# A change to a kernel

A Trainium2 kernel in raw Bass. Each change is traced through the code before it is run; then its result is given, and at the end why.

## The inputs

From the reference program:

~~~python
D_MODEL = 1024
BATCH = 1
SEQ = 2048
DEPTH = 1
DEC_BATCH = 8
DEC_SEQ = 1
PAST_LEN = 16384
PAGE_SIZE = 128
D_MIX = D_MODEL
W_A = D_MIX // 2
W_B = D_MIX - W_A
CHUNK = 128
H_A = 4
P_A = W_A // H_A
GROUP_B = 16
G_B = W_B // GROUP_B
N_STATE = 64
D_IN = 2 * W_A + W_B
N_EXPERTS = 16
N_EXPERT_GROUPS = 4
EXPERTS_PER_GROUP = N_EXPERTS // N_EXPERT_GROUPS
TOP_K = 2
D_FF_EXPERT = D_MODEL // 4
DEEPNORM_ALPHA = (2 * DEPTH) ** 0.25
DEEPNORM_BETA = (8 * DEPTH) ** -0.25
LN_EPS = 1e-5
DT_MIN = 1e-3
DT_MAX = 1e-1
kernel_name = "hymba_gmlp_s5_sharedrouter_moe_step"
~~~

The reference program's inputs, by name, type and shape:

~~~text
x_prompt: float32 [1, 2048, 1024]
x_sample: float32 [8, 1, 1024]
state_ssm_re: float32 [1, 8, 32, 64]
state_ssm_im: float32 [1, 8, 32, 64]
w_in: float32 [1, 1024, 1536]
w_out: float32 [1, 1024, 1024]
ln_v_g: float32 [1, 512]
ln_v_b: float32 [1, 512]
w_s: float32 [1, 4, 128, 128]
b_s: float32 [1, 4, 128]
ssm_a_re: float32 [1, 32, 64]
ssm_a_im: float32 [1, 32, 64]
ssm_log_dt: float32 [1, 32]
ssm_b_re: float32 [1, 32, 64, 16]
ssm_b_im: float32 [1, 32, 64, 16]
ssm_c_re: float32 [1, 32, 16, 64]
ssm_c_im: float32 [1, 32, 16, 64]
ssm_d: float32 [1, 32, 16]
w_glu: float32 [1, 32, 16, 16]
b_glu: float32 [1, 32, 16]
ln1_g: float32 [1, 1024]
ln1_b: float32 [1, 1024]
ln2_g: float32 [1, 1024]
ln2_b: float32 [1, 1024]
w_router: float32 [1024, 16]
router_bias: float32 [16]
w_gate: float32 [1, 16, 1024, 256]
w_up: float32 [1, 16, 1024, 256]
w_down: float32 [1, 16, 256, 1024]
~~~

## The kernel

This version passes the check below. Parts that the changes do not touch are left out, as marked.

~~~python
from contextlib import ExitStack, contextmanager
import concourse.bass as bass
from concourse import mybir
P = 128
F32 = mybir.dt.float32
I32 = mybir.dt.int32
U32 = mybir.dt.uint32
ACT = mybir.ActivationFunctionType
ALU = mybir.AluOpType
AX = mybir.AxisListType.X
D = 1024
KD = D // P
SEQ = 2048
NS = 8
WA = 512
FT = WA // P
HA = 4
G, Q, N = 32, 16, 64
PAIRS = G // 2
L = 16
HALF = L // 2
K = SEQ // L
SUP = 512
NSUP = SEQ // SUP
KS = SUP // L
# ... lines 26 to 46 left out
class Chain:
# ... lines 48 to 61 left out
        self.before, self.per = self.n, per
        self.base, self.n = i * per + self.before, 0
    def leave(self, times):
        assert self.n == self.per, f"{self.n} steps an iteration, not {self.per}"
        self.base, self.n = None, self.before + times * self.per
# ... lines 67 to 69 left out
def hybrid_step(nc, a, o):
    ctx = ExitStack()
    with ctx, nc.allow_non_contiguous_dma(reason="small parameters are laid out by state"):
        KB = 1024
# ... lines 74 to 97 left out
        ident = sb("ident", [P, P])
        ya = sb("ya", [P, FT, SEQ])
# ... lines 100 to 102 left out
        cb_re, cb_im = sb("cb_re", [P, PAIRS, 2, Q]), sb("cb_im", [P, PAIRS, 2, Q])
        k_lag = sb("k_lag", [P, 2, WA])
        xts = sb("xts", [P, KD, NS])
        mixs = sb("mixs", [NS, 2, WA])
# ... lines 107 to 110 left out
        w_xs = sb("w_xs", [P, KD, WA], where=pa)
        xt = sb("xt", [P, KD, SEQ], where=pa)
        pb = Place(nc, base + 80 * KB)
        w_u = sb("w_u", [P, KD, WA], where=pb)
        xin = sb("xin", [P, 4, D], where=pb)
        ust = sb("ust", [P, 4, L, KS], where=pb)
        v_re, v_im = sb("v_re", [P, 4, L, Q], where=pb), sb("v_im", [P, 4, L, Q], where=pb)
        q_mat = sb("q_mat", [P, 2, 2, L, Q], where=pb)
        s_mat = sb("s_mat", [P, 2, 4 * P], where=pb)
# ... lines 120 to 122 left out
        craw = s_mat[:, 0, :].rearrange("p (m t n) -> p m t n", m=2, t=2)
# ... lines 124 to 128 left out
        tv = sb("tv", [P, 4, L * Q], where=pb)
        tq = sb("tq", [P, 4, L * Q], where=pb)
        d_row = sb("d_row", [P, G, Q], where=pb)
        with phase() as ph:
            tp = [ph.enter_context(nc.psum_tensor(f"tp{i}", [P, SUP], F32)) for i in range(2)]
            pxs = [ph.enter_context(nc.psum_tensor(f"pxs{i}", [P, SUP], F32)) for i in range(2)]
            pu = [ph.enter_context(nc.psum_tensor(f"pu{i}", [P, SUP], F32)) for i in range(2)]
            pst = ph.enter_context(nc.psum_tensor("pst", [P, 4 * P], F32))
            pkv = ph.enter_context(nc.psum_tensor("pkv", [P, 2, 2 * Q], F32))
            (id_zero, id_ready, w_xs_in, w_u_in, w_v_in, xs_in, prm_in, b_in, c_in, d_in,
             xt_act, xt_dve, xs_prod, u_prod, xs_out, u_out, c_turned, c_copied, st_prod,
             st_out, kv_prod, kv_out, v_ready, q_ready, par3, sin1, lam_ready, cq_ready, ust_ready,
             dch, ach, gch, xsT_prod, xsT_out, k_stored, d_masked, kz, us_prod, us_out) = sems("""id_zero id_ready w_xs_in w_u_in w_v_in
             xs_in prm_in b_in c_in d_in xt_act xt_dve xs_prod u_prod xs_out
             u_out c_turned c_copied st_prod st_out kv_prod kv_out v_ready q_ready par3 sin1 lam_ready
             cq_ready ust_ready dch ach gch xsT_prod xsT_out k_stored d_masked kz us_prod us_out""")
            load_x = [phase_sem(f"x_loaded{i}") for i in range(4)]
            turned = [phase_sem(f"tile_turned{i}") for i in range(4)]
            ust_stored = [phase_sem(f"ust_stored{i}") for i in range(4)]
            q_stored = [phase_sem(f"q_stored{i}") for i in range(2)]
            s_stored = [phase_sem(f"s_stored{i}") for i in range(2)]
# ... lines 150 to 153 left out
            def _(sp):
                for c in range(4):
                    sp.dma_start(xin[:, c, :], x_rows[c * P:(c + 1) * P, :]).then_inc(load_x[c], 16)
                    if c == 0:
                        sp.dma_start(w_xs[:], w_in[:, :, 2 * WA:3 * WA]).then_inc(w_xs_in, 16)
                sp.dma_start(w_u[:], w_in[:, :, 0:WA]).then_inc(w_u_in, 16)
                def stores(s):
                    for f in range(FT):
                        sp.wait_ge(xs_out, s * FT + f + 1)
                        sp.dma_start(u_dram[f * P:(f + 1) * P, :, bass.ds(s * KS, KS)], ust[:, f]).then_inc(ust_stored[f], 16)
                    for f in range(4):
                        sp.wait_ge(st_out, s * 4 + f + 1)
                        sp.dma_start(sq_dram[s * 4 + f, :, 0, :], s_mat[:, f % 2, :]).then_inc(s_stored[f % 2], 16)
                with sp.Fori(0, NSUP - 1) as s:
                    for c in range(4):
                        sp.wait_ge(turned[c], s + 1)
                        sp.dma_start(xin[:, c, :], x_rows[bass.ds((s * 4 + 4 + c) * P, P), :]).then_inc(load_x[c], 16)
                    stores(s)
                stores(NSUP - 1)
                sp.wait_ge(us_prod, 1)
                sp.dma_start(w_xs[:], w_in[:, :, WA:2 * WA]).then_inc(w_v_in, 16)
# ... lines 175 to 177 left out
                for h in range(2):
                    sp.dma_start(k_dram[h * P:(h + 1) * P, :], k_lag[:, h, :]).then_inc(k_stored, 16)
                sp.dma_start(k_dram[2 * P:, :], tv[0:(HALF - 1) * Q].rearrange("p a b -> p (a b)")[:, 0:WA]).then_inc(k_stored, 16)
                sp.wait_ge(k_stored, 64)
                sp.wait_ge(w_v_in, 16)
                for f in range(FT):
                    sp.wait_ge(ust_stored[f], NSUP * 16)
                for b in range(2):
                    sp.wait_ge(s_stored[b], PAIRS // 2 * 16)
                    sp.wait_ge(q_stored[b], PAIRS // 2 * 16)
            @block.gpsimd
            def _(gp):
                gp.memset(ident[:], 0.0).then_inc(id_zero, 1)
                gp.wait_ge(id_zero, 1)
                gp.affine_select(out=ident[:], in_=ident[:], compare_op=ALU.not_equal, fill=1.0, base=0,
# ... lines 193 to 204 left out
                gp.wait_ge(cq_ready, 1)
                lag_re = p_re[:, 1:L + 1, :].rearrange("p d c -> p c d")
                lag_im = p_im[:, 1:L + 1, :].rearrange("p d c -> p c d")
                def q_pair(pair, b):
                    sh = [P, L, Q]
                    lr = lag_re[:, pair, :].unsqueeze(2).broadcast_to(sh)
                    li = lag_im[:, pair, :].unsqueeze(2).broadcast_to(sh)
                    cr = c_re[:, pair, :].unsqueeze(1).broadcast_to(sh)
                    cn = c_ni[:, pair, :].unsqueeze(1).broadcast_to(sh)
                    t = [tq[:, k, :].rearrange("p (d q) -> p d q", q=Q) for k in range(4)]
                    for k, (x, y) in enumerate([(cr, lr), (cn, li), (cn, lr), (cr, li)]):
# ... lines 216 to 224 left out
                with gp.Fori(0, PAIRS // 2 - 1) as i:
# ... lines 226 to 231 left out
                    ch.leave(PAIRS // 2 - 1)
            @block.scalar
            def _(act):
# ... lines 235 to 241 left out
                for m, name in enumerate(("ssm_c_re", "ssm_c_im")):
                    for t in range(2):
                        for h in range(2):
                            act.dma_start(craw[:, m, t, h * N:(h + 1) * N],
# ... lines 246 to 251 stand in the diff
                act.wait_ge(c_turned, 1)
                pc = pst[:, :].rearrange("p (m c) -> p m c", m=2)
                nc.scalar.copy(c_re[:].rearrange("p a b -> p (a b)"), pc[:, 0, :]).then_inc(c_copied, 1)
# ... lines 255 to 269 stand in the diff
            def _(dve):
# ... lines 271 to 276 stand in the diff
                def exp(out, x, k, r, whole):
                    ch(v.tensor_scalar(k, x, 1.4426950408889634, ROUND, ALU.mult, ALU.add))
                    ch(v.tensor_scalar(k, k, -ROUND, None, ALU.add))
                    ch(v.tensor_scalar(k, k, -126.0, 127.0, ALU.max, ALU.min))
# ... lines 281 to 299 left out
                for part in (TWO_PI_HI, TWO_PI_MID, TWO_PI_LO):
                    ch(v.scalar_tensor_tensor(ang, T[8], -part, ang, ALU.mult, ALU.add))
# ... lines 302 to 307 left out
                for part, pw in ((0, p_re), (1, p_im)):
                    ch.mark(v.tensor_tensor(pw[:, 1, :], T[4], unit[:, part, :], ALU.mult))
# ... lines 310 to 313 left out
                while have < L:
# ... lines 315 to 334 left out
                for k, (x, y) in enumerate([(nr, are), (ni, aim), (ni, are), (nr, aim)]):
# ... lines 336 to 345 left out
                for k, (x, y) in enumerate([(zr, braw[:, 0]), (zi, braw[:, 1]), (zr, braw[:, 1]), (zi, braw[:, 0])]):
# ... lines 347 to 353 left out
                for src, dst in ((c_re, cb_re), (c_ni, cb_im)):
# ... lines 355 to 357 left out
                v.memset(tm[:, 2, :], 0.0).then_inc(cq_ready, 1)
                def v_pair(pair, b):
                    sh = [P, L, Q]
                    lr, li = (x[:, pair, :].unsqueeze(2).broadcast_to(sh) for x in (lv_re, lv_im))
                    br, bi = (x[:, pair, :].unsqueeze(1).broadcast_to(sh) for x in (bb_re, bb_im))
                    t = [tv[:, k, :].rearrange("p (d q) -> p d q", q=Q) for k in range(4)]
                    for k, (x, y) in enumerate([(lr, br), (li, bi), (lr, bi), (li, br)]):
                        ch.mark(v.tensor_tensor(t[k], x, y, ALU.mult))
# ... lines 366 to 398 stand in the diff
                dve.wait_ge(kv_out, PAIRS)
                ch(v.tensor_tensor(k_lag[96:P, 1, :], k_lag[96:P, 1, :],
                                   d_row[96:P].rearrange("p g q -> p (g q)"), ALU.add))
                ch(v.memset(tv[:], 0.0))
                v.memset(tm[:, 2, :], 0.0).then_inc(kz, 1)
            @block.tensor
# ... lines 405 to 410 stand in the diff
                        mm = t.transpose(pst[:, (2 * m + h) * P:(2 * m + h + 1) * P], craw[:, m, h, :], ident[:])
                mm.then_inc(c_turned, 1)
                pe.wait_ge(xs_in, 16)
                for k in range(KD):
                    mm = t.transpose(tp[0][:, k * NS:(k + 1) * NS], xsin[:, k * P:(k + 1) * P], ident[0:NS, 0:NS])
# ... lines 416 to 468 stand in the diff
                        mm = t.matmul(banks[0][0:NS, :], xts[:, k, :], w[:, k, :], start=(k == 0), stop=(k == KD - 1))
                    mm.then_inc(us_prod, 1)
        pc = Place(nc, base + 80 * KB)
        cos_k, sin_k = sb("cos_k", [P, PAIRS, K], where=pc), sb("sin_k", [P, PAIRS, K], where=pc)
        us1 = sb("us1", [P, G, NS], where=Place(nc, Place.END - G * NS * 4))
        toep = sb("toep", [P, L, WA], where=pc)
        with phase() as ph:
# ... lines 476 to 481 left out
            vg = sb("vg", [P, 4, WA], where=pt)
            vn = sb("vn", [P, 4, WA], where=pt)
            wsr = vg[:, 3, :].rearrange("p (h m) -> p h m", h=HA)
            gt = k_lag
# ... lines 486 to 493 left out
            gs_row, bs8 = mixs[:, 1, :], sb("bs8", [NS, WA], where=pt)
            w00 = sb("w00", [NS, 2, HA], where=pt)
            pv = [ph.enter_context(nc.psum_tensor(f"pv{i}", [P, WA], F32)) for i in range(2)]
# ... lines 497 to 499 left out
            psv = ph.enter_context(nc.psum_tensor("psv", [NS, WA], F32))
# ... lines 501 to 509 left out
            def _(sp):
# ... lines 511 to 513 left out
                sp.dma_start(gs_row, bass.AP(tensor=a["ln_v_g"].tensor, offset=0, ap=[[0, NS], [1, WA]])).then_inc(smp_in, 16)
                sp.dma_start(bs8[:], bass.AP(tensor=a["ln_v_b"].tensor, offset=0, ap=[[0, NS], [1, WA]])).then_inc(smp_in, 16)
# ... lines 516 to 518 left out
                for j in range(L):
                    sp.dma_start(toep[:, j, :], k_dram[(L - 1 - j) * Q:(L - 1 - j) * Q + P, :]).then_inc(toep_in, 16)
# ... lines 521 to 523 left out
                sp.wait_ge(toep_in, L * 16)
# ... lines 525 to 546 left out
            def _(act):
                act.wait_ge(w_turned, 1)
                nc.scalar.copy(wst[:], pw[:, :, :]).then_inc(w_copied, 1)
                def gelus(i, first):
                    for b in range(4):
# ... lines 552 to 554 left out
                        nc.scalar.activation(vg[:, b, :], pv[b % 2][:, :], ACT.Gelu_apprx_tanh).then_inc(v_gelu, 1)
# ... lines 556 to 560 left out
                nc.scalar.activation(vg[0:NS, 0, :], psv[:, :], ACT.Gelu_apprx_tanh).then_inc(vs_gelu, 1)
            @block.vector
            def _(dve):
# ... lines 564 to 629 left out
                def gate_tile(c, b):
# ... lines 631 to 635 left out
                    part = ya[:, :, bass.ds(c * P, P)]
                    v.tensor_tensor(part, gt[:, b % 2, :].rearrange("p (h l) -> p h l", h=HA), part, ALU.mult).then_inc(gated, 1)
# ... lines 638 to 658 left out
                v.tensor_tensor(mixs[:, 0, :], gt[0:NS, 1, :], us[:, 0, :], ALU.mult).then_inc(mixa_set, 1)
                dve.wait_ge(w_turned, 2)
                v.tensor_copy(mixs_t[:, 0:FT, :], pmt[:, :].rearrange("p (f s) -> p f s", s=NS)).then_inc(mixa_set, 1)
# ... lines 662 to 697 left out
        yb = sb("yb", [P, FT, SEQ], where=Place(nc, base))
        w_out = sb("w_out", [P, KD, D], where=Place(nc, base + 32 * KB))
        w_out_in = nc.alloc_semaphore("w_out_in")
        with phase() as ph:
# ... lines 702 to 714 left out
            sg = sb("sg", [P, 2, SUP], where=ps_)
# ... lines 716 to 718 left out
            ys_row = sb("ys_row", [NS, WA], where=ps_)
# ... lines 720 to 722 left out
            wglu = sb("wglu", [P, FT, Q], where=pt)
            wbd = k_lag[:, 0, :].rearrange("p (f g q) -> p f g q", f=FT, g=8)
            bglu = sb("bglu", [P, FT], where=pt)
            d8 = k_lag[0:NS, 1, :]
            yts = sb("yts", [P, 2, FT, NS], where=pt)
            pst = [ph.enter_context(nc.psum_tensor(f"p_state{i}", [P, 2, P + NS], F32)) for i in range(2)]
            py = [[ph.enter_context(nc.psum_tensor(f"p_y{i}{g}", [P, 2, L, Q], F32)) for g in range(2)] for i in range(2)]
            ptr = [ph.enter_context(nc.psum_tensor(f"p_turn{i}", [P, 4, P], F32)) for i in range(2)]
            pgl = [py[1][g][:].rearrange("p g j q -> p (g j q)") for g in range(2)]
            (wg_in, wg_set, col_in, s_prod, y_prod, w_rot, h_set, bus_set, y_gelu, y_turned, yb_set,
             glu_prod, glu_sig, glu_set, cdch, h0_in, h0_turned, h0_set, hs_set, ys_prod, ys_set, ys_gelu, ys_turned,
             ys_copied, gs_prod, gs_sig, mix_set, st_turned, st_copied, out_stored, fin_set, fin_turned,
             fin_copied, v_zero) = sems("""wg_in wg_set c_col_in s_prod y_prod w_rot h_set bus_set
             y_gelu y_turned yb_set glu_prod glu_sig glu_set cdch h0_in h0_turned h0_set hs_set ys_prod ys_set ys_gelu
             ys_turned ys_copied gs_prod gs_sig mix_set st_turned st_copied out_stored fin_set fin_turned fin_copied
# ... lines 738 to 743 left out
            def _(sp):
                def u_view(pair, h, g):
                    return u_dram[bass.ds((pair * 2 + g) * Q, Q), h * HALF:(h + 1) * HALF, :].rearrange("q j k -> j q k")
                def load(pair, b):
                    for h in range(2):
                        for g in range(2):
                            sp.dma_start(umat[:, b, h, g, 0:K], u_view(pair, h, g)).then_inc(pair_in[b], 16)
                    sp.dma_start(umat[:, b, 1, :, K:K + NS], us1[:, bass.ds(pair * 2, 2), :]).then_inc(pair_in[b], 16)
                    sp.dma_start(sq[:, b], sq_dram[pair]).then_inc(pair_in[b], 16)
                for b in range(PS):
                    load(b, b)
                with sp.Fori(0, PAIRS // PS - 1) as i:
# ... lines 756 to 766 stand in the diff
                sp.wait_ge(st_copied, 8)
                sp.dma_start(o["re_sample"][0].rearrange("s g n -> s (g n)"), h_rows[:, 0, :]).then_inc(out_stored, 16)
                sp.dma_start(o["im_sample"][0].rearrange("s g n -> s (g n)"), h_rows[:, 1, :]).then_inc(out_stored, 16)
                sp.wait_ge(out_stored, 64)
            @block.gpsimd
            def _(gp):
                gp.dma_start(wglu[:], bass.AP(tensor=a["w_glu"].tensor, offset=0,
                             ap=[[Q, P], [P * Q, FT], [1, Q]])).then_inc(wg_in, 16)
                gp.dma_start(bglu[:], bass.AP(tensor=a["b_glu"].tensor, offset=0, ap=[[1, P], [P, FT]])).then_inc(col_in, 16)
                gp.dma_start(d8, bass.AP(tensor=a["ssm_d"].tensor, offset=0, ap=[[0, NS], [1, WA]])).then_inc(col_in, 16)
                gp.wait_ge(wg_in, 16)
                gp.tensor_copy(wbd, wglu[:].unsqueeze(2).broadcast_to([P, FT, 8, Q])).then_inc(wg_set, 1)
                gp.wait_ge(wg_set, 1)
                gp.affine_select(out=wbd, in_=wbd, compare_op=ALU.is_ge, fill=0.0, base=0,
                                 pattern=[[0, FT], [-Q, 8], [0, Q]], channel_multiplier=1).then_inc(wg_set, 1)
                gp.wait_ge(wg_set, 2)
                gp.affine_select(out=wbd, in_=wbd, compare_op=ALU.is_ge, fill=0.0, base=Q - 1,
                                 pattern=[[0, FT], [Q, 8], [0, Q]], channel_multiplier=-1).then_inc(wg_set, 1)
            @block.scalar
            def _(act):
                def quad(i):
                    for b in range(4):
                        act.wait_ge(y_prod, i * 4 + b + 1)
                        for g in range(2):
                            nc.scalar.activation(ytok[:, :, 2 * b + g, :], py[b % 2][g][:, 0],
                                                 ACT.Gelu_apprx_tanh).then_inc(y_gelu, 1)
                    for j in range(4):
                        act.wait_ge(y_turned, i * 4 + j + 1)
                        nc.scalar.copy(yb[:, i, :].rearrange("p (k j) -> p j k", j=L)[:, 4 * j:4 * j + 4, :],
# ... lines 796 to 811 stand in the diff
                                         bias=bglu[:, f:f + 1]).then_inc(gs_sig, 1)
            @block.vector
            def _(dve):
                v = nc.vector
# ... lines 816 to 819 left out
                def scan_pair(pair, b, first):
                    dve.wait_ge(s_prod, pair + 1)
                    c, s = cos_k[:, pair, :], sin_k[:, pair, :]
                    sr, si = pst[b][:, 0, 0:K], pst[b][:, 1, 0:K]
                    t = [rot[:, k, :] for k in range(8)]
                    for k, (x, y) in enumerate([(c, sr), (s, si), (c, si), (s, sr)]):
                        ch.mark(v.tensor_tensor(t[k], x, y, ALU.mult))
                    v.tensor_copy(bus[:, :, pair, :], pst[b][:, :, K:K + NS]).then_inc(bus_set, 1)
# ... lines 828 to 831 left out
                    dve.wait_ge(w_rot, pair + 1)
                    decay = r16[:, pair:pair + 1] if isinstance(pair, int) else r16[:, bass.ds(pair, 1)]
# ... lines 834 to 837 left out
                    for k, (x, y) in enumerate([(c, t[6]), (s, t[7]), (c, t[7]), (s, t[6])]):
                        ch.mark(v.tensor_tensor(t[k], x, y, ALU.mult))
                    ch.settle()
                    if not first:
                        dve.wait_ge(y_prod, pair - 1)
# ... lines 843 to 845 left out
                    dve.wait_ge(h_set, pair + 1)
                    fp = fin[:, :, pair:pair + 1] if isinstance(pair, int) else fin[:, :, bass.ds(pair, 1)]
# ... lines 848 to 850 left out
                with dve.Fori(1, PAIRS // 2) as i:
                    ch.enter(i - 1, 26)
                    for b in range(2):
                        scan_pair(i * 2 + b, b, False)
                    ch.leave(PAIRS // 2 - 1)
# ... lines 856 to 861 stand in the diff
                              .rearrange("p (r c s) -> p r c s", r=2, c=PAIRS)).then_inc(h0_set, 1)
                dve.wait_ge(h0_set, 1)
                sh = [P, PAIRS, NS]
                lr, li = (x[:, 1, :].unsqueeze(2).broadcast_to(sh) for x in (p_re, p_im))
                for k, (x, y) in enumerate([(lr, h0[:, 0]), (li, h0[:, 1]), (lr, h0[:, 1]), (li, h0[:, 0])]):
# ... lines 867 to 874 left out
                ch(v.tensor_tensor(ys_row[:], d8, us[:, 1, :], ALU.mult))
                dve.wait_ge(ys_prod, 1)
                v.tensor_tensor(ys_row[:], psy[:, :], ys_row[:], ALU.add).then_inc(ys_set, 1)
                for n in range(8):
# ... lines 879 to 888 stand in the diff
            def _(pe):
                t = nc.tensor
                def states(pair, slot, first, count):
                    b = slot % 2
                    pe.wait_ge(pair_in[slot], count * 96)
                    if not first:
                        pe.wait_ge(w_rot, pair - 1)
                        pe.wait_ge(bus_set, pair - 1)
                    for r in range(2):
                        for g in range(2):
                            lhs = [smat[:, slot, h, r, g * N:(g + 1) * N] for h in range(2)]
                            dst = pst[b][g * N:(g + 1) * N, r, :]
# ... lines 901 to 904 left out
                def outputs(pair, slot, first):
                    b = slot % 2
                    if not first:
                        pe.wait_ge(y_gelu, pair * 2 - 2)
                    for g in range(2):
                        dst = py[b][g][:, 0]
                        col = (pair * 2 + g) * Q
                        t.matmul(dst, umat[:, slot, 0, g, 0:K], toep[:, :, bass.ds(col, Q)], start=True, stop=False)
                        t.matmul(dst[:, HALF:L, :], umat[:, slot, 1, g, 0:K], toep[:, 0:HALF, bass.ds(col, Q)],
                                 start=False, stop=False)
                    pe.wait_ge(h_set, pair + 1)
# ... lines 916 to 920 left out
                    mm.then_inc(y_prod, 1)
                def quad(i, first, last):
                    for b in range(4):
                        if not (last and b == 3):
# ... lines 925 to 927 left out
                    for j in range(L):
                        if j % 4 == 0 and not (first and j < 8):
                            pe.wait_ge(yb_set, i * 4 + j // 4 - 1)
                        mm = t.transpose(ptr[j // 4 % 2][:, j % 4, :], ytok[:, j].rearrange("p g q -> p (g q)"), ident[:])
# ... lines 932 to 935 left out
                with pe.Fori(1, QUADS - 1) as i:
                    quad(i, False, False)
                quad(QUADS - 1, False, True)
                pe.wait_ge(fin_set, 1)
                pe.wait_ge(yb_set, 4 * QUADS)
# ... lines 941 to 946 stand in the diff
                    for c in range(PAIRS):
                        mm = t.transpose(flat[:, (r * PAIRS + c) * NS:(r * PAIRS + c + 1) * NS],
                                         h_rows[:, r, c * P:(c + 1) * P], ident[0:NS, 0:NS])
                mm.then_inc(h0_turned, 1)
                pe.wait_ge(hs_set, 2)
                for c in range(PAIRS):
                    dst = psy[:, c * 2 * Q:(c + 1) * 2 * Q]
                    t.matmul(dst, h0[:, 0, c, :], cb_re[:, c].rearrange("p h q -> p (h q)"), start=True, stop=False)
                    mm = t.matmul(dst, h0[:, 1, c, :], cb_im[:, c].rearrange("p h q -> p (h q)"), start=False, stop=True)
                mm.then_inc(ys_prod, 1)
                pe.wait_ge(fin_copied, 1)
                for n in range(8):
                    if n >= 2:
                        pe.wait_ge(st_copied, n - 1)
                    for c in range(4):
                        mm = t.transpose(ptr[n % 2][0:NS, c, :], h0[:, n // 4, (n % 4) * 4 + c, :], ident[:])
                    mm.then_inc(st_turned, 1)
                pe.wait_ge(ys_gelu, 1)
# ... lines 965 to 977 stand in the diff
                                  yts[:, 0, f, :], start=True, stop=True)
                mm.then_inc(gs_prod, 1)
        TILES = CH + 1
        late = Place(nc, base + 150 * KB)
        scores = sb("scores", [P, TILES, E], where=late)
        w_slots = sb("w_slots", [P, 4, 3 * KD * FF], where=Place(nc, base + 53 * KB))
        with phase() as ph:
# ... lines 985 to 989 left out
            x1t = sb("x1t", [P, 2, KD, P], where=pt)
            mixt = sb("mixt", [P, 2, KD, P], where=pt)
            g1_row, b1_row = sb("g1_row", [P, D], where=pt), sb("b1_row", [P, D], where=pt)
            w_r = sb("w_r", [P, KD, E], where=pt)
# ... lines 994 to 998 left out
            po = [[ph.enter_context(nc.psum_tensor(f"p_out{i}{n}", [P, SUP], F32)) for n in range(2)] for i in range(2)]
# ... lines 1000 to 1009 left out
            def _(sp):
# ... lines 1011 to 1021 left out
                with sp.Fori(0, CH // 2 - 1) as i:
                    for b in range(2):
                        sp.wait_ge(z_set, i * 4 + 2 * b + 2)
                        sp.dma_start(xres[:, b, :], a["x_prompt"][0, bass.ds((i * 2 + 2 + b) * P, P), :]).then_inc(xres_in[b], 16)
# ... lines 1026 to 1040 left out
            def _(gp):
# ... lines 1042 to 1044 left out
                def copies(c, b, first):
# ... lines 1046 to 1048 left out
                    gp.tensor_copy(mixt[:, b, 0:FT], ya[:, :, cols]).then_inc(mix_copied, 1)
                    gp.tensor_copy(mixt[:, b, FT:KD], yb[:, :, cols]).then_inc(mix_copied, 1)
# ... lines 1051 to 1063 left out
            def _(act):
                def tile(c, b, half, n=P):
# ... lines 1066 to 1072 left out
                    nc.scalar.copy(x1t[:, b, 0:4, 0:n], ptr[0][:, :, 0:n]).then_inc(x1t_act, 1)
# ... lines 1074 to 1088 left out
            def _(dve):
# ... lines 1090 to 1113 left out
                def turn(c, b, first=False, n=P):
                    dve.wait_ge(x1_turned, c + 1)
                    if not first:
                        dve.wait_ge(r_prod, c - 1)
                    v.tensor_copy(x1t[:, b, 4:8, 0:n], ptr[1][:, :, 0:n]).then_inc(x1t_dve, 1)
# ... lines 1119 to 1136 left out
            def _(pe):
# ... lines 1138 to 1147 left out
                def turn(c, b, first, n=P):
                    pe.wait_ge(x1_set, c + 1)
                    if not first:
                        pe.wait_ge(x1t_act, c)
                        pe.wait_ge(x1t_dve, c)
                    for k in range(KD):
                        mm = t.transpose(ptr[k // 4][:, k % 4, 0:n], x1[0:n, b, k * P:(k + 1) * P], ident[0:n, 0:n])
                    mm.then_inc(x1_turned, 1)
# ... lines 1156 to 1163 left out
                pe.wait_ge(w_out_in, 16)
# ... lines 1165 to 1195 left out
        with phase() as ph:
# ... lines 1197 to 1262 left out
            def _(gp):
# ... lines 1264 to 1284 left out
                def gather(i, b, first):
# ... lines 1286 to 1288 left out
                    gp.tensor_copy(gi[:, b:b + 1], g_idx[:, bass.ds(i, 1)]).then_inc(gi_set, 1)
# ... lines 1290 to 1293 left out
                def add(i, b, first):
                    if not first:
                        gp.wait_ge(added, i * 16)
                    gp.tensor_copy(si[:, b:b + 1], s_idx[:, bass.ds(i, 1)]).then_inc(si_set, 1)
# ... lines 1298 to 1317 left out
            def _(dve):
# ... lines 1319 to 1421 left out
                def turn(i, b):
                    dve.wait_ge(x_turned, i + 1)
                    v.tensor_copy(xgt[:, b, 4:8, :], pt_x[1][:, :, :]).then_inc(xt_dve, 1)
# ... lines 1425 to 1433 left out
                def result(i, b, first):
# ... lines 1435 to 1437 left out
                    v.tensor_copy(yo[:, b, SUP:D], pd[1][:, :]).then_inc(yo_dve, 1)
# ... lines 1439 to 1457 left out
            def _(act):
                def turn(i):
                    act.wait_ge(x_turned, i + 1)
                def turn_b(i, b):
                    act.wait_ge(x_turned, i + 1)
                    nc.scalar.copy(xgt[:, b, 0:4, :], pt_x[0][:, :, :]).then_inc(xt_act, 1)
# ... lines 1464 to 1472 left out
                def result(i, b, first):
# ... lines 1474 to 1476 left out
                    nc.scalar.copy(yo[:, b, 0:SUP], pd[0][:, :]).then_inc(yo_act, 1)
# ... lines 1478 to 1488 left out
            def _(pe):
# ... lines 1490 to 1508 left out
                def turn(i, b, first):
                    pe.wait_ge(xg_in[b], (i - b) * (16 // GS) + 16)
                    if not first:
                        pe.wait_ge(xt_act, i)
                        pe.wait_ge(xt_dve, i)
                    for k in range(KD):
                        mm = t.transpose(pt_x[k // 4][:, k % 4, :], xg[:, b, k:D:KD], ident[:])
                    mm.then_inc(x_turned, 1)
                def gate_up(i, b, first):
# ... lines 1518 to 1520 left out
                    pe.wait_ge(xt_act, i + 1)
                    pe.wait_ge(xt_dve, i + 1)
# ... lines 1523 to 1566 left out
        with phase() as ph:
# ... lines 1568 to 1581 left out
            def _(sp):
# ... lines 1583 to 1586 left out
                with sp.Fori(0, CH // SL - 1) as i:
                    for b in range(SL):
                        sp.wait_ge(out_set, i * SL + b + 1)
                        sp.dma_start(zi[:, b, :], acc_dram[bass.ds((i * SL + SL + b) * P, P), :]).then_inc(acc_in[b], 16)
# ... lines 1591 to 1593 left out
            def _(act):
                with act.Fori(0, CH // SL) as i:
                    for b in range(SL):
                        act.wait_ge(out_set, i * SL + b + 1)
                        act.dma_start(o["y_prompt"][0, bass.ds((i * SL + b) * P, P), :], zo[:, b, :]).then_inc(y_stored[b], 16)
# ... lines 1599 to 1614 left out
            def _(dve):
                v = nc.vector
                ch = Chain(dve, gdch)
                def norm(c, b, turn, n=P):
                    dve.wait_ge(acc_in[b], (turn + 1) * 16)
# ... lines 1620 to 1627 left out
                    if not (isinstance(turn, int) and turn == 0):
                        dve.wait_ge(y_stored[b], turn * 16)
# ... lines 1630 to 1656 left out
~~~

## The check

Each version is built for the chip and then run in the instruction-level simulator with its race detector on. The run must end, and the outputs must be finite and agree with the reference within bounds. A version can fail by a data race, a semaphore race, a deadlock, NaN or inf, wrong values, a read of memory that it has not written, or a refusal by the build. The simulator fills memory that was never written with NaN and refuses most reads of bytes that still belong to an earlier tile.

## Change 1, to the kernel above

~~~diff
--- before.py
+++ after.py
@@ -246,6 +246,16 @@
                                           bass.AP(tensor=a[name].tensor, offset=(t * 16 + h) * Q * N,
                                                   ap=[[2 * Q * N, 8], [N, Q], [1, N]])).then_inc(c_in, 16)
                 act.dma_start(xsin[:], a["x_sample"][:, 0, :]).then_inc(xs_in, 16)
+                def turned_x(s, c):
+                    act.wait_ge(turned[c], s + 1)
+                    nc.scalar.copy(xt[:, 0:4, bass.ds(s * SUP + c * P, P)],
+                                   tp[0][:, :].rearrange("p (k n) -> p k n", k=4)).then_inc(xt_act, 1)
+                def u_tile(s, f):
+                    act.wait_ge(u_prod, s * FT + f + 1)
+                    nc.scalar.activation(ya[:, f, bass.ds(s * SUP, SUP)], pu[f % 2][:, :],
+                                         ACT.Gelu_apprx_tanh).then_inc(u_out, 1)
+                for c in range(4):
+                    turned_x(0, c)
                 act.wait_ge(par3, 2)
                 nc.scalar.activation(unit[:, 1, :], tm[:, 6, :], ACT.Sin).then_inc(sin1, 1)
                 nc.scalar.activation(unit[:, 0, :], tm[:, 7, :], ACT.Sin).then_inc(sin1, 1)
@@ -255,15 +265,19 @@
                 nc.scalar.mul(c_ni[:].rearrange("p a b -> p (a b)"), pc[:, 1, :], -1.0).then_inc(c_copied, 1)
                 act.wait_ge(xsT_prod, 1)
                 nc.scalar.copy(xts[:], tp[0][:, 0:KD * NS].rearrange("p (k n) -> p k n", n=NS)).then_inc(xsT_out, 1)
-                with act.Fori(0, NSUP) as s:
-                    for c in range(4):
-                        act.wait_ge(turned[c], s + 1)
-                        nc.scalar.copy(xt[:, 0:4, bass.ds(s * SUP + c * P, P)],
-                                       tp[0][:, :].rearrange("p (k n) -> p k n", k=4)).then_inc(xt_act, 1)
+                for f in range(2):
+                    u_tile(0, f)
+                for f in range(2):
+                    turned_x(1, f)
+                for f in range(2, 4):
+                    u_tile(0, f)
+                    turned_x(1, f)
+                with act.Fori(1, NSUP - 1) as s:
                     for f in range(FT):
-                        act.wait_ge(u_prod, s * FT + f + 1)
-                        nc.scalar.activation(ya[:, f, bass.ds(s * SUP, SUP)], pu[f % 2][:, :],
-                                             ACT.Gelu_apprx_tanh).then_inc(u_out, 1)
+                        u_tile(s, f)
+                        turned_x(s + 1, f)
+                for f in range(FT):
+                    u_tile(NSUP - 1, f)
                 act.wait_ge(us_prod, 2)
                 nc.scalar.activation(us[:, 0, :], pu[0][0:NS, :], ACT.Gelu_apprx_tanh).then_inc(us_out, 1)
             @block.vector
@@ -271,6 +285,12 @@
                 v = nc.vector
                 ch = Chain(dve, dch)
                 T = [tm[:, k, :] for k in range(16)]
+                def turned_x(s, c):
+                    dve.wait_ge(turned[c], s + 1)
+                    v.tensor_copy(xt[:, 4:8, bass.ds(s * SUP + c * P, P)],
+                                  tp[1][:, :].rearrange("p (k n) -> p k n", k=4)).then_inc(xt_dve, 1)
+                for c in range(4):
+                    turned_x(0, c)
                 are, aim, dt, ad, ang = prm[:, 0, :], prm[:, 1, :], T[0], T[1], T[5]
                 ch(v.memset(cb_re[:], 0.0))
                 ch(v.memset(cb_im[:], 0.0))
@@ -366,33 +386,51 @@
                     ch.settle()
                     v.tensor_tensor(v_re[:, b], t[0], t[1], ALU.subtract).then_inc(v_ready, 1)
                     v.tensor_tensor(v_im[:, b], t[2], t[3], ALU.add).then_inc(v_ready, 1)
-                def super_tile(s, first):
-                    for c in range(4):
-                        dve.wait_ge(turned[c], s + 1)
-                        v.tensor_copy(xt[:, 4:8, bass.ds(s * SUP + c * P, P)],
-                                      tp[1][:, :].rearrange("p (k n) -> p k n", k=4)).then_inc(xt_dve, 1)
+                def xs_tile(s, f, first):
+                    dve.wait_ge(xs_prod, s * FT + f + 1)
+                    if not first:
+                        dve.wait_ge(ust_stored[f], s * 16)
+                    v.tensor_copy(ust[:, f].rearrange("p j k -> p k j"),
+                                  pxs[f % 2][:, :].rearrange("p (k j) -> p k j", j=L)).then_inc(xs_out, 1)
+                def v_tile(s, f, first):
+                    if not first or f:
+                        dve.wait_ge(v_ready, s * 8 + 2 * f)
+                    v_pair(s * 4 + f, f)
+                def results(s, f, first):
+                    b = f % 2
+                    dve.wait_ge(st_prod, s * 4 + f + 1)
+                    if not first or f > 1:
+                        dve.wait_ge(s_stored[b], (s * 2 + f // 2) * 16)
+                    v.tensor_copy(s_mat[:, b, :], pst[:, :]).then_inc(st_out, 1)
+                    dve.wait_ge(kv_prod, s * 4 + f + 1)
+                    v.tensor_copy(k_lag[:, :, bass.ds((s * 4 + f) * 2 * Q, 2 * Q)], pkv[:, :, :]).then_inc(kv_out, 1)
+                def super_tile(s, last):
                     for f in range(FT):
-                        dve.wait_ge(xs_prod, s * FT + f + 1)
-                        if not first:
-                            dve.wait_ge(ust_stored[f], s * 16)
-                        v.tensor_copy(ust[:, f].rearrange("p j k -> p k j"),
-                                      pxs[f % 2][:, :].rearrange("p (k j) -> p k j", j=L)).then_inc(xs_out, 1)
-                        if not first or f:
-                            dve.wait_ge(v_ready, s * 8 + 2 * f)
-                        v_pair(s * 4 + f, f)
-                    for f in range(4):
-                        b = f % 2
-                        dve.wait_ge(st_prod, s * 4 + f + 1)
-                        if not first or f > 1:
-                            dve.wait_ge(s_stored[b], (s * 2 + f // 2) * 16)
-                        v.tensor_copy(s_mat[:, b, :], pst[:, :]).then_inc(st_out, 1)
-                        dve.wait_ge(kv_prod, s * 4 + f + 1)
-                        v.tensor_copy(k_lag[:, :, bass.ds((s * 4 + f) * 2 * Q, 2 * Q)], pkv[:, :, :]).then_inc(kv_out, 1)
-                super_tile(0, True)
-                with dve.Fori(1, NSUP) as s:
+                        v_tile(s, f, False)
+                        xs_tile(s, f, False)
+                        if not last:
+                            turned_x(s + 1, f)
+                        results(s, f, False)
+                for f in range(2):
+                    xs_tile(0, f, True)
+                for f in range(2):
+                    turned_x(1, f)
+                for f in range(2):
+                    v_tile(0, f, True)
+                for f in range(2, FT):
+                    xs_tile(0, f, True)
+                    turned_x(1, f)
+                    v_tile(0, f, True)
+                    if f == 2:
+                        results(0, 0, True)
+                        results(0, 1, True)
+                results(0, 2, True)
+                results(0, 3, True)
+                with dve.Fori(1, NSUP - 1) as s:
                     ch.enter(s - 1, 16)
                     super_tile(s, False)
-                    ch.leave(NSUP - 1)
+                    ch.leave(NSUP - 2)
+                super_tile(NSUP - 1, True)
                 dve.wait_ge(us_prod, 1)
                 v.tensor_copy(us[:, 1, :], pxs[0][0:NS, :]).then_inc(us_out, 1)
                 dve.wait_ge(d_masked, 1)
@@ -405,6 +443,52 @@
             def _(pe):
                 t = nc.tensor
                 pe.wait_ge(id_ready, 1)
+                def turn(s, c, first):
+                    pe.wait_ge(load_x[c], s * 16 + 16)
+                    for h in range(2):
+                        if not first or c:
+                            pe.wait_ge((xt_act, xt_dve)[h], s * 4 + c)
+                        for k in range(4):
+                            kk = 4 * h + k
+                            mm = t.transpose(tp[h][:, k * P:(k + 1) * P], xin[:, c, kk * P:(kk + 1) * P], ident[:])
+                    mm.then_inc(turned[c], 1)
+                def project(s, f, first):
+                    if f == 0:
+                        pe.wait_ge(xt_act, s * 4 + 4)
+                        pe.wait_ge(xt_dve, s * 4 + 4)
+                    for w, banks, prod, out in ((w_xs, pxs, xs_prod, xs_out), (w_u, pu, u_prod, u_out)):
+                        if first and f == 0:
+                            pe.wait_ge(w_xs_in if w is w_xs else w_u_in, 16)
+                        if not first or f > 1:
+                            pe.wait_ge(out, s * FT + f - 1)
+                        for k in range(KD):
+                            mm = t.matmul(banks[f % 2][:, :], w[:, k, f * P:(f + 1) * P],
+                                          xt[:, k, bass.ds(s * SUP, SUP)], start=(k == 0), stop=(k == KD - 1))
+                        mm.then_inc(prod, 1)
+                def pair_mats(s, f, first):
+                    pair = s * 4 + f
+                    pe.wait_ge(v_ready, s * 8 + 2 * f + 2)
+                    if not first or f:
+                        pe.wait_ge(st_out, s * 4 + f)
+                    for h in range(2):
+                        for m, vm in enumerate((v_re, v_im)):
+                            win = vm[:, f].rearrange("p d q -> p (d q)")[:, h * P:(h + 1) * P]
+                            mm = t.transpose(pst[:, (2 * h + m) * P:(2 * h + m + 1) * P], win, ident[:])
+                    mm.then_inc(st_prod, 1)
+                    if first and f == 0:
+                        pe.wait_ge(cq_ready, 1)
+                    if not first or f:
+                        pe.wait_ge(kv_out, s * 4 + f)
+                    for h in range(2):
+                        for m, (vm, cm) in enumerate(((v_re, cb_re), (v_im, cb_im))):
+                            win = vm[:, f].rearrange("p d q -> p (d q)")[:, h * P:(h + 1) * P]
+                            mm = t.matmul(pkv[:, h, :], win, cm[:, pair].rearrange("p h q -> p (h q)"),
+                                          start=(m == 0), stop=(m == 1))
+                    mm.then_inc(kv_prod, 1)
+                for c in range(4):
+                    turn(0, c, True)
+                project(0, 0, True)
+                project(0, 1, True)
                 pe.wait_ge(c_in, 128)
                 for m in range(2):
                     for h in range(2):
@@ -416,53 +500,24 @@
                 mm.then_inc(xsT_prod, 1)
                 pe.wait_ge(xsT_out, 1)
                 pe.wait_ge(c_copied, 2)
-                def super_tile(s, first):
-                    for c in range(4):
-                        pe.wait_ge(load_x[c], s * 16 + 16)
-                        for h in range(2):
-                            if not first or c:
-                                pe.wait_ge((xt_act, xt_dve)[h], s * 4 + c)
-                            for k in range(4):
-                                kk = 4 * h + k
-                                mm = t.transpose(tp[h][:, k * P:(k + 1) * P], xin[:, c, kk * P:(kk + 1) * P], ident[:])
-                        mm.then_inc(turned[c], 1)
-                    pe.wait_ge(xt_act, s * 4 + 4)
-                    pe.wait_ge(xt_dve, s * 4 + 4)
-                    if first:
-                        pe.wait_ge(w_xs_in, 16)
+                turn(1, 0, False)
+                turn(1, 1, False)
+                project(0, 2, True)
+                turn(1, 2, False)
+                pair_mats(0, 0, True)
+                pair_mats(0, 1, True)
+                project(0, 3, True)
+                turn(1, 3, False)
+                pair_mats(0, 2, True)
+                pair_mats(0, 3, True)
+                with pe.Fori(1, NSUP - 1) as s:
                     for f in range(FT):
-                        for w, banks, prod, out in ((w_xs, pxs, xs_prod, xs_out), (w_u, pu, u_prod, u_out)):
-                            if first and f == 0 and w is w_u:
-                                pe.wait_ge(w_u_in, 16)
-                            if not first or f > 1:
-                                pe.wait_ge(out, s * FT + f - 1)
-                            for k in range(KD):
-                                mm = t.matmul(banks[f % 2][:, :], w[:, k, f * P:(f + 1) * P],
-                                              xt[:, k, bass.ds(s * SUP, SUP)], start=(k == 0), stop=(k == KD - 1))
-                            mm.then_inc(prod, 1)
-                    for f in range(4):
-                        pair = s * 4 + f
-                        pe.wait_ge(v_ready, s * 8 + 2 * f + 2)
-                        if not first or f:
-                            pe.wait_ge(st_out, s * 4 + f)
-                        for h in range(2):
-                            for m, vm in enumerate((v_re, v_im)):
-                                win = vm[:, f].rearrange("p d q -> p (d q)")[:, h * P:(h + 1) * P]
-                                mm = t.transpose(pst[:, (2 * h + m) * P:(2 * h + m + 1) * P], win, ident[:])
-                        mm.then_inc(st_prod, 1)
-                        if first and f == 0:
-                            pe.wait_ge(cq_ready, 1)
-                        if not first or f:
-                            pe.wait_ge(kv_out, s * 4 + f)
-                        for h in range(2):
-                            for m, (vm, cm) in enumerate(((v_re, cb_re), (v_im, cb_im))):
-                                win = vm[:, f].rearrange("p d q -> p (d q)")[:, h * P:(h + 1) * P]
-                                mm = t.matmul(pkv[:, h, :], win, cm[:, pair].rearrange("p h q -> p (h q)"),
-                                              start=(m == 0), stop=(m == 1))
-                        mm.then_inc(kv_prod, 1)
-                super_tile(0, True)
-                with pe.Fori(1, NSUP) as s:
-                    super_tile(s, False)
+                        project(s, f, False)
+                        turn(s + 1, f, False)
+                        pair_mats(s, f, False)
+                for f in range(FT):
+                    project(NSUP - 1, f, False)
+                    pair_mats(NSUP - 1, f, False)
                 for w, banks, out in ((w_xs, pxs, xs_out), (w_u, pu, u_out)):
                     pe.wait_ge(out, NSUP * FT)
                     for k in range(KD):
@@ -756,11 +811,11 @@
                     for b in range(PS):
                         sp.wait_ge(y_prod, i * PS + b + 1)
                         load(i * PS + PS + b, b)
-                sp.wait_ge(y_prod, PAIRS)
-                sp.dma_start(w_out[:], a["w_out"][0].rearrange("(k p) n -> p k n", p=P)).then_inc(w_out_in, 16)
                 sp.wait_ge(y_turned, 4 * QUADS)
                 sp.dma_start(h_rows[:, 0, :], a["state_ssm_re"][0].rearrange("s g n -> s (g n)")).then_inc(h0_in, 16)
                 sp.dma_start(h_rows[:, 1, :], a["state_ssm_im"][0].rearrange("s g n -> s (g n)")).then_inc(h0_in, 16)
+                sp.wait_ge(y_prod, PAIRS)
+                sp.dma_start(w_out[:], a["w_out"][0].rearrange("(k p) n -> p k n", p=P)).then_inc(w_out_in, 16)
                 sp.wait_ge(fin_copied, 1)
                 sp.dma_start(o["re_prompt"][0, 0].rearrange("(c g) n -> c (g n)", g=2), fin_t[:, 0, :]).then_inc(out_stored, 16)
                 sp.dma_start(o["im_prompt"][0, 0].rearrange("(c g) n -> c (g n)", g=2), fin_t[:, 1, :]).then_inc(out_stored, 16)
@@ -796,16 +851,16 @@
                                        ptr[j % 2][:, :, :]).then_inc(yb_set, 1)
                 with act.Fori(0, QUADS) as i:
                     quad(i)
-                act.wait_ge(ys_set, 1)
-                nc.scalar.activation(mixs[:, 1, :], ys_row[:, 0:WA], ACT.Gelu_apprx_tanh).then_inc(ys_gelu, 1)
-                act.wait_ge(ys_turned, 1)
-                nc.scalar.copy(yts[:, 0], pst[1][:, 0, 0:FT * NS].rearrange("p (f s) -> p f s", s=NS)).then_inc(ys_copied, 1)
                 act.wait_ge(col_in, 32)
                 for n in range(4 * FT):
                     act.wait_ge(glu_prod, n + 1)
                     if n >= 2:
                         act.wait_ge(glu_set, n - 1)
                     nc.scalar.activation(sg[:, n % 2, :], pgl[n % 2], ACT.Sigmoid, bias=bglu[:, n // 4:n // 4 + 1]).then_inc(glu_sig, 1)
+                act.wait_ge(ys_set, 1)
+                nc.scalar.activation(mixs[:, 1, :], ys_row[:, 0:WA], ACT.Gelu_apprx_tanh).then_inc(ys_gelu, 1)
+                act.wait_ge(ys_turned, 1)
+                nc.scalar.copy(yts[:, 0], pst[1][:, 0, 0:FT * NS].rearrange("p (f s) -> p f s", s=NS)).then_inc(ys_copied, 1)
                 act.wait_ge(gs_prod, 1)
                 for f in range(FT):
                     nc.scalar.activation(yts[:, 1, f, :], pst[1][:, 0, 64 + f * NS:64 + (f + 1) * NS], ACT.Sigmoid,
@@ -856,6 +911,10 @@
                 v.memset(rot[:, 0, :], 0.0).then_inc(fin_set, 1)
                 dve.wait_ge(fin_turned, 1)
                 v.tensor_copy(fin_t[:], ptr[0][0:PAIRS, 0:2, :]).then_inc(fin_copied, 1)
+                for n in range(4 * FT):
+                    dve.wait_ge(glu_sig, n + 1)
+                    part = yb[:, n // 4, (n % 4) * SUP:(n % 4 + 1) * SUP]
+                    v.tensor_tensor(part, part, sg[:, n % 2, :], ALU.mult).then_inc(glu_set, 1)
                 dve.wait_ge(bus_set, PAIRS)
                 dve.wait_ge(h0_turned, 1)
                 v.tensor_copy(h0[:], ptr[1][:, :, :].rearrange("p a b -> p (a b)")[:, 0:2 * PAIRS * NS]
@@ -879,10 +938,6 @@
                     dve.wait_ge(st_turned, n + 1)
                     v.tensor_copy(h_rows[:, n // 4, (n % 4) * 512:(n % 4 + 1) * 512],
                                   ptr[n % 2][0:NS].rearrange("p a b -> p (a b)")).then_inc(st_copied, 1)
-                for n in range(4 * FT):
-                    dve.wait_ge(glu_sig, n + 1)
-                    part = yb[:, n // 4, (n % 4) * SUP:(n % 4 + 1) * SUP]
-                    v.tensor_tensor(part, part, sg[:, n % 2, :], ALU.mult).then_inc(glu_set, 1)
                 dve.wait_ge(gs_sig, FT)
                 v.tensor_tensor(mixs_t[:, FT:KD, :], yts[:, 0], yts[:, 1], ALU.mult).then_inc(mix_set, 1)
             @block.tensor
@@ -941,6 +996,13 @@
                 for r in range(2):
                     mm = t.transpose(ptr[0][0:PAIRS, r, :], fin[:, r, :], ident[:])
                 mm.then_inc(fin_turned, 1)
+                pe.wait_ge(wg_set, 3)
+                for n in range(4 * FT):
+                    if n >= 2:
+                        pe.wait_ge(glu_sig, n - 1)
+                    f = n // 4
+                    t.matmul(pgl[n % 2], wbd[:, f].rearrange("p g q -> p (g q)"), yb[:, f, (n % 4) * SUP:(n % 4 + 1) * SUP],
+                             start=True, stop=True).then_inc(glu_prod, 1)
                 pe.wait_ge(h0_in, 32)
                 flat = ptr[1][:, :, :].rearrange("p a b -> p (a b)")
                 for r in range(2):
@@ -965,13 +1027,6 @@
                 for f in range(FT):
                     mm = t.transpose(pst[1][:, 0, f * NS:(f + 1) * NS], mixs[:, 1, f * P:(f + 1) * P], ident[0:NS, 0:NS])
                 mm.then_inc(ys_turned, 1)
-                pe.wait_ge(wg_set, 3)
-                for n in range(4 * FT):
-                    if n >= 2:
-                        pe.wait_ge(glu_sig, n - 1)
-                    f = n // 4
-                    t.matmul(pgl[n % 2], wbd[:, f].rearrange("p g q -> p (g q)"), yb[:, f, (n % 4) * SUP:(n % 4 + 1) * SUP],
-                             start=True, stop=True).then_inc(glu_prod, 1)
                 pe.wait_ge(ys_copied, 1)
                 for f in range(FT):
                     mm = t.matmul(pst[1][:, 0, 64 + f * NS:64 + (f + 1) * NS], wbd[:, f].rearrange("p g q -> p (g q)"),
~~~

### Trace

1. The hunks, in order.
- ACT head: `turned_x(s, c)` (`tp[0]` to `xt[:, 0:4]`, `xt_act`) and `u_tile(s, f)` (`pu` to `ya`, `u_out`) become helpers; `turned_x(0, 0..3)` moves ahead of `par3`.
- ACT loop: tile s's gelus alternate with the copies of tile s+1; the last tile is peeled.
- DVE head: `turned_x(0, 0..3)` (`tp[1]`, `xt_dve`) moves ahead of the parameter chain.
- DVE tile: `xs_tile`, `v_tile`, `results` are interleaved per f instead of running in two separate f loops; `ch.leave(NSUP - 2)`.
- PE: `turn`, `project`, `pair_mats`, in a new order around the `craw` and `xsin` transposes.
- SP, third phase: the `w_out` load moves behind the `h_rows` loads.
- ACT, DVE, PE, third phase: the GLU loops move ahead of the sample-state work.
- The SP block of the first phase, with `stores(s)`, is unchanged.

2. Does the early order on `tp[0]` and `pst` hold? PE runs `turn(0, 0..3)`, `project(0,0)`, `project(0,1)`, then the `xsin` transposes into `tp[0]`. `project(0,0)` waits `xt_act >= 4`, so ACT has read all four halves by then. `turn(1,0)` writes `tp[0]` after `pe.wait_ge(xsT_out, 1)`, and `pair_mats(0,0)` writes `pst` after `c_copied >= 2`. Both banks are closed by those waits.

3. Can the moved `turned_x(0, c)` copies block the parameter chain? ACT and DVE need only `turned[c] >= 1`. PE needs `id_ready`, `load_x[c] >= 16` and the earlier copies for that. `par3` then comes from DVE and is met after its four copies. PE's `xsT_out` wait needs ACT past `par3` and `c_turned`; the latter is raised by PE before it waits. Nothing circular there.

4. First tile by hand. `turn(1,0)` needs `load_x[0] >= 32`; SP issues that load once `turned[0] >= 1`.
- `turn(1,1)` needs `xt_act, xt_dve >= 5`. ACT reaches `turned_x(1,0)` after `u_tile(0,0)`, `u_tile(0,1)`; DVE after `xs_tile(0,0)`, `xs_tile(0,1)`. Those projections are already issued.
- `project(0,2)` needs `xs_out, u_out >= 1`, met. `turn(1,2)` needs 6, met by `turned_x(1,1)` on both engines.
- DVE then runs `v_tile(0,0)`, `v_tile(0,1)`, `xs_tile(0,2)`, `turned_x(1,2)`, `v_tile(0,2)`, `results(0,0)`, `results(0,1)`. PE's `pair_mats(0,0)` and `(0,1)` need `v_ready` 2 and 4 and `st_out`, `kv_out` 1; all arrive.
- `project(0,3)` needs 2, `turn(1,3)` needs 7; both are met. DVE then runs `xs_tile(0,3)`, which brings `xs_out` to 4.

5. `results(0,2)` has f > 1, so it waits `s_stored[0] >= 16`. SP's `stores(0)` first waits `xs_out` 1, 2, 3, 4, then stores `s_mat` slot 0 on `st_out >= 1`. `xs_tile(0,3)` stands before `results(0,2)` in this peeled tile, so `xs_out` is 4 and SP proceeds. After the tile, `s_stored[0]` and `s_stored[1]` reach 32 each.

6. Does the loop body keep that property? For s = 1 DVE runs, per f, `v_tile`, `xs_tile`, `turned_x(s + 1, f)`, `results`. At entry `xs_out` = 4, `st_out` = 4.
- f = 0: PE `project(1,0)` waits `xt_act, xt_dve >= 8` and `out >= 3`; met. `xs_tile(1,0)` waits `ust_stored[0] >= 16`; met. `xs_out` = 5. `turn(2,0)` needs `load_x[0] >= 48`; SP issues it after `stores(0)` with `turned[0] >= 2`. `results(1,0)` waits `s_stored[0] >= (1*2 + 0)*16 = 32`; met. `st_out` = 5.
- f = 1: `xs_out` = 6. `results(1,1)` waits `s_stored[1] >= 32`; met. `st_out` = 6.
- f = 2: `xs_out` = 7. `results(1,2)` waits `s_stored[0] >= (1*2 + 1)*16 = 48`.

7. Who brings `s_stored[0]` from 32 to 48? Only `sp.dma_start(sq_dram[s * 4 + f, :, 0, :], s_mat[:, f % 2, :]).then_inc(s_stored[f % 2], 16)` in `stores(1)` with f = 0. Before it SP runs the whole loop `for f in range(FT): sp.wait_ge(xs_out, s * FT + f + 1)`, whose last trip asks `xs_out >= 8`. The eighth increment is `xs_tile(1,3)`, which follows `results(1,2)` in DVE's program. So DVE waits for SP's store and SP waits for DVE's later copy.

8. Could another increment break it? `xs_out` is raised only in `xs_tile` on DVE among the printed lines. For `s_stored[b]`, the final wait `PAIRS // 2 * 16` = 128 equals the eight SP stores per slot, leaving no room for another producer. The Trainium skill's architecture page says each engine has its own instruction stream and synchronizes only through semaphores, so neither stream can skip its wait. The old order had all four `xs_tile` copies before any `results`, which kept SP's order satisfiable. The cycle does not depend on timing.

9. Does the Chain count hold? `super_tile` has four `v_pair` calls with four marks, 16 steps, matching `ch.enter(s - 1, 16)`; s = 1 and 2 are two trips, matching `ch.leave(NSUP - 2)`. The peeled tile adds 16 outside the loop. No assertion arises from the printed lines; the head of `Chain` is left out.

10. Is overwriting `v_re[:, f]` guarded? `v_tile(1, f)` follows `results(0, f)`, which waited `kv_prod >= f + 1`, the last PE read of that slice. Closed.

11. GLU move. PE writes `pgl`, which aliases `py[1]`, after the retained `yb_set >= 4 * QUADS`; the last y gelus precede those copies on ACT. For n >= 2 it waits `glu_sig >= n - 1`, ACT waits `glu_set >= n - 1` before reusing `sg`, and DVE multiplies only after `glu_sig >= n + 1`, hence after the matmul read `yb`. All three engines now place GLU between `fin_turned` or `fin_copied` and the `h0` work, so the orders agree. `w_out` is still loaded only behind `y_prod >= PAIRS`.

12. Weighing: the early reuse of `tp`, `pst`, `pu` and `pxs` is ordered, and the third-phase move shows no fault. The cycle at s = 1, f = 2 is met on every schedule: DVE at `s_stored[0] >= 48`, SP at `xs_out >= 8`, with PE and ACT stalling behind them. No race or bad value is seen earlier, so a deadlock in the first phase is the forecast.

Verdict before the run: it deadlocks (chance of passing: 3 in 100).

### Result

The version deadlocked.

~~~text
DeadlockException: Deadlock detected!
simulate(): machine quiescent with 6 timeline(s) still parked — deadlock:
  Core 0: DVE waits for SP, SP waits for DVE.
  The program has branches, so an instruction said to be still to come may never run.
  Core 0: DVE is stuck at I-949 (TensorCopy, kernel.py:404): s_stored0 (Sem153) is 32 and must be >= 48. SP I-177 (DMACopy, kernel.py:166) adds 16 on each pass of its loop, and SP is stuck in that loop at I-7676; 3 more instructions would add to it.
  Core 0: SP is stuck at I-7676 (FusedRegOps, just before kernel.py:163): xs_out (Sem114) is 7 and must be >= 8. DVE I-824 (TensorCopy, kernel.py:393) adds 1 on each pass of its loop, and DVE is stuck in that loop at I-949; 7 more instructions would add to it.
  Core 0: PE is stuck at I-1569 (RegisterAlu, just before kernel.py:476): v_ready (Sem122) is 14 and must be >= 16. DVE I-816 (TensorTensor, kernel.py:387) adds 1 on each pass of its loop, and DVE is stuck in that loop at I-949; 15 more instructions would add to it.
  Core 0: PL is stuck at I-1740 (EventSemaphore, just before kernel.py:87): barrier_Pool_Activation_PE_DVE_SP_gather (Sem96) is 0 and must be >= 4. ACT I-1731 (Drain, just after kernel.py:282) would add 1, but comes 28 instructions after I-7692, where ACT is stuck; 47 more instructions would add to it.
  Core 0: ACT is stuck at I-7692 (FusedRegOps, just before kernel.py:255): u_prod (Sem113) is 8 and must be >= 9. PE I-1383 (Matmult, kernel.py:465) adds 1 on each pass of its loop, and PE is stuck in that loop at I-1569; 7 more instructions would add to it.
~~~

## Trying a fix

Step 7 found it: DVE holds `s_stored0` at 32, needing 48, while SP holds `xs_out` at 7, needing 8. Merging the two loops of `stores` makes SP's store order follow the interleaved DVE order and keeps the new DVE schedule.

~~~diff
--- before.py
+++ after.py
@@ -162,5 +162,4 @@
                         sp.wait_ge(xs_out, s * FT + f + 1)
                         sp.dma_start(u_dram[f * P:(f + 1) * P, :, bass.ds(s * KS, KS)], ust[:, f]).then_inc(ust_stored[f], 16)
-                    for f in range(4):
                         sp.wait_ge(st_out, s * 4 + f + 1)
                         sp.dma_start(sq_dram[s * 4 + f, :, 0, :], s_mat[:, f % 2, :]).then_inc(s_stored[f % 2], 16)
~~~

At s = 1 SP now asks `xs_out >= 5`, then `st_out >= 5`, and its slot 0 store brings `s_stored[0]` to 48 before `results(1, 2)`. The peeled first tile also fits: `results(0, 0)` needs no store. Tile loads still follow a finished `stores(s - 1)`. Counts per semaphore are unchanged. The remaining risk is the moved third phase, which this run never reached and whose buffer placements are partly left out. Chance of passing: 86 in 100.

The patched version passed the check.

The run confirms that the cycle is gone and that the moved third phase passes; the patched version was not run on a chip. The patch cures the fault. It gives up issuing the later `ust` stores before the first `s_mat` store of a tile. In "a finished `stores(s - 1)`" the stores are only issued: SP does not wait for their completion. Moving all four `xs_tile` copies ahead of `results` on DVE alone would not serve: `xs_tile(1, 2)` would wait for PE's `project(1, 2)`, which stands behind `pair_mats(1, 1)`, and that waits `st_out >= 5` from `results(1, 0)` (read from the code, not run). In the first sentence of the try, "holds" should read "waits with": SP raises `s_stored[0]` and DVE raises `xs_out`.

## Why change 1 failed

The rule is that the increment which a wait needs must not stand, on its producer's path, behind something that the waiting engine does only after that wait; it comes from the code and the message. Before the change, all four `xs_tile` copies of a tile preceded any `results`, which protected the same SP loops. A chip would be harmed too: the Trainium skill's page on debugging hangs lists an unsatisfiable set of semaphore waits as a usual cause (not run).

The trace in hindsight. Steps 6 and 7 decided it, and the message bears them out; step 8 rightly rules out a rescue.

Step 11 errs in "All three engines now place GLU between `fin_turned` or `fin_copied` and the `h0` work". On ACT the printed loop stands after the `quad(i)` loop and `col_in`, and before `ys_set`; it touches neither `fin_turned` nor `h0`. The orders still agree.

Step 9 rests in part on `Chain` lines that are left out, as it says.

The failing run got through tile 0, which settles the doubts about blocking in steps 3 to 5. It did not reach step 11's phase; the patched version keeps those lines and passes.

To carry over. When one engine's copies of two kinds are interleaved per slice, replay the unchanged storing queue against the new order: each store that frees a slot must not sit behind a wait that only a later copy on the blocked engine can meet.
